# A change to a kernel

A Trainium2 kernel in raw Bass. Each change is traced through the code before it is run; then its result is given, and at the end why.

## The inputs

From the reference program:

~~~python
D_MODEL = 1024
BATCH = 1
SEQ = 256
DEPTH = 2
N_MIXERS = 2
CONV_WIDTH = 31
SSM_GROUP = 16
SSM_GROUPS = D_MODEL // SSM_GROUP
SSM_STATE = 64
DT_MIN = 1e-3
DT_MAX = 1e-1
D_FF_DENSE = 2816
N_EXPERTS = 8
TOP_K = 2
D_FF_EXPERT = 3584
NORM_EPS = 1e-6
N_CONV_LAYERS = (DEPTH + 1) // 2
N_SSM_LAYERS = DEPTH // 2
kernel_name = "hybrid_conformer_s5_moe_adaln"
F32 = jnp.float32
~~~

The reference program's inputs, by name, type and shape:

~~~text
x: float32 [1, 256, 1024]
c: float32 [1, 1024]
mod_w: float32 [2, 1024, 6144]
mod_b: float32 [2, 6144]
norm1_g: float32 [2, 1024]
norm2_g: float32 [2, 1024]
conv_w_pw1: float32 [1, 1024, 2048]
conv_b_pw1: float32 [1, 2048]
conv_w_dw: float32 [1, 31, 1024]
conv_b_dw: float32 [1, 1024]
conv_ln_g: float32 [1, 1024]
conv_ln_b: float32 [1, 1024]
conv_w_pw2: float32 [1, 1024, 1024]
conv_b_pw2: float32 [1, 1024]
ssm_a_re: float32 [1, 64, 64]
ssm_a_im: float32 [1, 64, 64]
ssm_log_dt: float32 [1, 64]
ssm_b_re: float32 [1, 64, 64, 16]
ssm_b_im: float32 [1, 64, 64, 16]
ssm_c_re: float32 [1, 64, 16, 64]
ssm_c_im: float32 [1, 64, 16, 64]
ssm_d: float32 [1, 1024]
ssm_w_glu: float32 [1, 1024, 2048]
ssm_b_glu: float32 [1, 2048]
ffn_w_gate: float32 [1, 1024, 2816]
ffn_w_up: float32 [1, 1024, 2816]
ffn_w_down: float32 [1, 2816, 1024]
moe_w_router: float32 [1, 1024, 8]
moe_b_router: float32 [1, 8]
moe_w_gate: float32 [1, 8, 1024, 3584]
moe_w_up: float32 [1, 8, 1024, 3584]
moe_w_down: float32 [1, 8, 3584, 1024]
final_norm_g: float32 [1024]
~~~

## The kernel

This version passes the check below. Parts that the changes do not touch are left out, as marked.

~~~python
from contextlib import ExitStack
import numpy as np
import concourse.bass as bass
from concourse import mybir
F32 = mybir.dt.float32
F32R = mybir.dt.float32r
I32 = mybir.dt.int32
ACT = mybir.ActivationFunctionType
ALU = mybir.AluOpType
AX = mybir.AxisListType
P = 128
D, T, DEPTH = 1024, 256, 2
KC = D // P
TB = T // P
# ... lines 15 to 21 left out
H = T // 2
NG = 8
FD, FE, NE = 2816, 3584, 8
# ... lines 25 to 54 left out
WHERE = {(k, i): n for n, (k, i) in enumerate(STREAM)}
# ... lines 56 to 61 left out
    kind, i = STREAM[n]
# ... lines 63 to 75 left out
UNIT = {x: n for n, x in enumerate(UNITS)}
def unit_used(u):
    kind, i, k = UNITS[u]
    return {"pw2": ("pw2_done", 4 * i + 2 * k + 2), "gu": ("gu_done", 2 * i + k + 1),
            "down": ("down_used", 2 * i + 2), "glu": ("pair_done", KC + 2 * i + k + 1)}[kind]
FT = FE // 512
def expert_halves():
    out = []
    for j in range(FT):
        out += [("G", j, h) for h in range(2)] + [("U", j, h) for h in range(2)]
        if j >= 2:
            out += [("D", j - 2, h) for h in range(2)]
    return out + [("D", j, h) for j in (FT - 2, FT - 1) for h in range(2)]
HALVES = expert_halves()
NH = len(HALVES)
AT = {x: n for n, x in enumerate(HALVES)}
RAW_SLOTS = 14
HI_SLOTS, LO_SLOTS = 3, 2
assert NH % RAW_SLOTS == 0 and NH % HI_SLOTS == 0 and NH % LO_SLOTS == 0
HW = 2048
T_AFTER = {AT[("U", j + 1, 1)]: j for j in range(FT - 1)}
T_AFTER[AT[("D", FT - 3, 1)]] = FT - 1
NCOMB = 2 * TB
COMB_AFTER = {AT[("U", m, 1)]: m for m in range(NCOMB)}
COMB_SLOTS = list(COMB_AFTER)
SEL_T_AFTER = AT[("U", 4, 1)]
GATHER_AFTER = {AT[("D", FT - 3, 1)]: 0, AT[("D", FT - 2, 1)]: 1}
SMALLS = 3
MAX_NARROW = NE + 3
MAX_ROWS = NE + 4
TAIL = 64
TINY = 32
NARROWS = NE - 2 - SMALLS
COPY_AFTER = {AT[(kind, j, 1)]: (kind, j) for kind in "GU" for j in range(FT)}
FOLD_AFTER = {AT[("U", j, 1)] + 2: j for j in range(FT)}
NEXT_GATHER_AFTER = {AT[("U", 4, 0)] - 2: 0, AT[("U", 5, 0)] - 2: 1}
FIRST_GATES_AFTER = AT[("G", 6, 0)]
assert not set(NEXT_GATHER_AFTER) & set(FOLD_AFTER)
RING_SLOTS, FIRST_SLOTS = 9, 12
SMALL_COLS = ((0, TAIL), (TAIL, TAIL + TINY), (TAIL + TINY, P))
COL_TILES = [(n, c) for n, (a, b) in enumerate(SMALL_COLS) for c in range(a, b, 32)]
HALF_TILES = [(n, c) for n in range(2) for c in range(n * TAIL, (n + 1) * TAIL, 32)]
def trio_groups():
    out = []
    for j in range(FT):
        out += [("U", j), ("G", j)]
        if j:
            out.append(("D", j - 1))
    return out + [("D", FT - 1)]
LEAD, CLOSE = 3, 3
GROUP_FREE = (2, 6, 10, 13)
def mixed_units():
    groups = [[("trio", kind, j, h) for h in range(2)] for kind, j in trio_groups()]
    both = [("wide", "UG", j, h) for j in range(FT) for h in range(2)]
    down = [("wide", "D", j, h) for j in range(FT) for h in range(2)]
# ... lines 131 to 133 left out
    for n, unit in enumerate(both):
# ... lines 135 to 137 left out
    for n, unit in enumerate(down):
# ... lines 139 to 141 left out
    assert len(groups) == CLOSE
# ... lines 143 to 145 left out
MIXED = mixed_units()
NU = len(MIXED)
AT_MIXED = {x: u for u, x in enumerate(MIXED)}
def mixed_loads():
    out = []
    for u, (of, kind, j, h) in enumerate(MIXED):
        if of == "trio":
            out += [(u, 1 + n, kind, j, h) for n in range(SMALLS)]
# ... lines 154 to 156 left out
LOADS = mixed_loads()
NQ = len(LOADS)
assert NQ == (SMALLS + 1) * NH
FIRST_LOAD = {}
for _q, _x in enumerate(LOADS):
    FIRST_LOAD.setdefault(_x[0], _q)
WIDE_LOADS = [q for q, x in enumerate(LOADS) if x[1] == 0]
WIDE_NO = {q: w for w, q in enumerate(WIDE_LOADS)}
WIDE_FIRST = AT_MIXED[("wide", "UG", 0, 0)]
WIDE_LAST = AT_MIXED[("wide", "D", FT - 1, 1)]
TAIL_GATHER_AT = AT_MIXED[("trio", "U", 0, 1)]
COMBINE_AT = AT_MIXED[("trio", "G", 0, 1)]
WIDE_SCATTER_AT = WIDE_LAST + 2
TRIO_G_END = {AT_MIXED[("trio", "G", j, 1)]: j for j in range(FT)}
# ... lines 171 to 177 stand in the diff
for _u, _j in WIDE_T.items():
    assert _u < AT_MIXED[("wide", "D", _j, 0)]
    assert _j == FT - 1 or _u < AT_MIXED[("wide", "UG", _j + 1, 0)]
def load_slot(q):
    return q if q < FIRST_SLOTS else (q - FIRST_SLOTS) % RING_SLOTS
def load_before(q):
    return max(r for r in range(q) if load_slot(r) == load_slot(q))
def load_count(i, q):
    uses = sum(load_slot(r) == load_slot(q) for r in range(q + 1))
    return ((i + 1) * (NH // RAW_SLOTS) + uses) * 16
for _u, _j in WIDE_END.items():
    assert _u > max(x[0] for x in LOADS[:FIRST_SLOTS])
def silu_at(j):
    return 4 * j + 1
def tail_copy_at(j):
    return 4 * j + 2
def high_at(j):
    return 4 * j + 3
def tail_silu_at(j):
    return 4 * j + 4
# ... lines 198 to 203 left out
FIRST_UNITS, FIRST_TURNS, FIRST_COPIES, FIRST_ROWS, FIRST_SUMS = NH, FT, 2 * FT, 2, NCOMB
FIRST_MADE, FIRST_USED, FIRST_COPIED = 1 + TB, 1, 3
SEL_TAIL, SEL_SMALL = FIRST_MADE + TB, FIRST_MADE + TB + SMALLS * TB
GATE_WIDE = SEL_SMALL + 2 * TB
GATE_SMALL = GATE_WIDE + SMALLS * TB
XB_COPIED, GATE_W_COPIED, GATE_S_COPIED = 3, 4, 5
SU, SG, SD = 3, 1, (5, 4)
WU, WG, WT, TR = 0, 2, 7, 6
OUT_MAIN, OUT_TAIL = (WU, WG), (WT, TR)
SUM_BANKS = (WU, WT, WG, TR)
LAST_BANKS = (WU, WG) + SD
FIN_SLOT = load_slot(NQ - RING_SLOTS)
assert FIN_SLOT + 1 < RING_SLOTS
MAGIC = 1.5 * 2.0 ** 23
LOG2E = 1.4426950408889634
LN2_HI, LN2_LO = 0.693359375, -2.12194440e-4
TWO_PI = [6.28125, 0.0019350051879882812, 3.0199159819567e-7]
EXP_COEF = [1.0 / 5040, 1.0 / 720, 1.0 / 120, 1.0 / 24, 1.0 / 6, 0.5, 1.0]
ROWS = {}
for _tile, _names in enumerate([
        [("mod_b", 96)],
# ... lines 225 to 234 left out
def trunk(nc, x, c, mod_w, mod_b, norm1_g, norm2_g, w_pw1, b_pw1, w_dw, b_dw, ln_g, ln_b, w_pw2,
          b_pw2, a_re, a_im, log_dt, b_re, b_im, c_re, c_im, ssm_d, w_glu, b_glu, w_gate, w_up,
          w_down, w_router, b_router, e_gate, e_up, e_down, final_g, out):
    ctx = ExitStack()
    with ctx:
# ... lines 240 to 242 left out
        def sem(name):
            return ctx.enter_context(nc.semaphore(name))
        KB = 1024
        ring = at("ring", [P, RAW_SLOTS * HW], 0)
# ... lines 247 to 249 left out
        bbT = [at(f"bbT_{n}", [P, KC, P], LOW + 4 * KB * n) for n, _ in enumerate("ri")]
        cT = [at(f"cT_{n}", [P, KC, P], LOW + 8 * KB + 4 * KB * n) for n, _ in enumerate("ri")]
# ... lines 252 to 262 left out
        B = 112 * KB
        x_tok = at("x_tok", [P, TB, D], B)
# ... lines 265 to 278 left out
        part = at("part", [P, 4, H], B + 41 * KB)
# ... lines 280 to 283 left out
        whi = at("whi", [P, HI_SLOTS, HW], B, F32R)
        wlo = at("wlo", [P, LO_SLOTS, HW], B + 24 * KB, F32R)
        acc = at("acc", [P, TB, D], B + 40 * KB)
        sq_late = at("sq_late", [P, KC, T], B + 40 * KB)
        y_tok = at("y_tok", [P, TB, D], B + 48 * KB)
        g2_row = at("g2_row", [P, D], B + 56 * KB)
        y_exp = at("y_exp", [P, D], B + 60 * KB)
        yx_lo = at("yx_lo", [P, D], B + 60 * KB, F32R)
        fin_g = at("fin_g", [P, D], FIN_SLOT * HW * 4)
        fin_sq = at("fin_sq", [P, NCOMB, 512], (FIN_SLOT + 1) * HW * 4)
# ... lines 294 to 340 left out
        hhW = [at(f"hhW_{j}", [P, 4, P], hidden(2 * j), F32R) for j in range(FT)]
        hlW = [at(f"hlW_{j}", [P, 4, P], hidden(2 * j + 1), F32R) for j in range(FT)]
        hb = [at(f"hb_{j}", [P, 4, TAIL], 88 * KB + KB * j) for j in range(FT)]
# ... lines 344 to 353 left out
        hs = at("hs", [P, 2, 4, P], 184 * KB)
        selTS = at("selTS", [P, T], 188 * KB)
        selTW = at("selTW", [P, 2 * T], M + 1024)
        five = at("five", [P, SMALLS + 1, 4], M + 3072)
# ... lines 358 to 369 left out
        psum = [ctx.enter_context(nc.psum_tensor(f"bank{n}", [P, 512], F32)) for n in range(8)]
# ... lines 371 to 379 left out
        def early(n, parts):
            s = slot_of(n)
            return ring[:, s * 4096:(s + 1) * 4096].rearrange("p (k n) -> p k n", k=parts)
        def unit_views(u):
# ... lines 384 to 386 left out
            if kind == "down":
                w, lo = (t[:, s * 4096:s * 4096 + 2048].rearrange("p (k g n) -> p k g n", k=2, g=2)
                         for t in (ring, ring_lo))
                return w, lo, hi.rearrange("p (k g n) -> p k g n", k=2, g=2)
            w, lo = (t[:, s * 4096:(s + 1) * 4096].rearrange("p (k n) -> p k n", k=KC)
                     for t in (ring, ring_lo))
# ... lines 393 to 432 left out
            sem(n) for n in ("log_done", "rank_done", "mask_ready", "diag_ready", "g2_done"))
        logT_ready, logit_t = sem("logT_ready"), sem("logit_t")
        tok_t, tok_c, exp2_in, exp2 = sem("tok_t"), sem("tok_c"), sem("exp2_in"), sem("exp2")
        items_ready, g2row_ready = sem("items_ready"), sem("g2row_ready")
        picks_made, picks_used, picks_copied = sem("picks_made"), sem("picks_used"), sem("picks_copied")
        unit_done = sem("unit_done")
# ... lines 439 to 445 stand in the diff
            sem(n) for n in ("s_ready", "he_ready", "t_done", "hh_ready", "hl_ready"))
        yx_ready, comb_done, comb_used = (sem(n) for n in ("yx_ready", "comb_done", "comb_used"))
        sel_ready, sel_t, selT_ready = (sem(n) for n in ("sel_ready", "sel_t", "selT_ready"))
        yxh_ready, yxl_ready = sem("yxh_ready"), sem("yxl_ready")
        gath_done, xh_ready, xl_ready = sem("gath_done"), sem("xh_ready"), sem("xl_ready")
        fin_var, fin_std, fin_ready = (sem(n) for n in ("fin_var", "fin_std", "fin_ready"))
# ... lines 452 to 461 left out
        def mc(l, v, kc=None):
            a = modc[:, l * 6 + v, :]
            return a if kc is None else a[:, kc:kc + 1]
# ... lines 465 to 488 left out
        def load_rows(eng, names):
            for name in names:
                tile, r, k = ROWS[name]
                dst = ldt_rows[r:r + k, 0:2] if name == "log_dt" else rows[r:r + k, tile, :]
                eng.dma_start(dst, row_srcs[name]).then_inc(rows_in, 16)
        @block.sync
        def _(sp):
            sp.dma_start(x_tok[:, 0, :], x[0, 0:P, :]).then_inc(x_in, 16)
            load_rows(sp, ROW_NAMES[1::2])
            for n, (kind, i) in enumerate(STREAM):
                prev = n - EARLY_SLOTS
                if n == WHERE[("pw1", 0)] + 1:
                    for n, w in enumerate((b_re, b_im)):
                        sp.dma_start(braw[n][:, :, :], w[0].rearrange("g s c -> (g s) c").rearrange("(i p) c -> p i c", p=P)).then_inc(s5b_in, 16)
                    for n, w in enumerate((c_re, c_im)):
                        sp.dma_start(craw[n][:, :, :], w[0].rearrange("g c s -> (g c) s").rearrange("(k p) s -> p k s", p=P)).then_inc(s5c_in, 16)
                if prev >= 0:
                    name, count = consumed(prev)
                    sp.wait_ge(CONSUMED[name], count)
                a = arr[slot_of(n)]
                if kind == "mod":
                    (l, v), h = MOD_ORDER[i // 2], i % 2
                    src = mod_w[l, :, v * D + h * 512:v * D + (h + 1) * 512]
                    sp.dma_start(early(n, KC), src.rearrange("(k p) n -> p k n", p=P)).then_inc(a, 16)
                elif kind in ("pw1", "glu"):
                    w = w_pw1 if kind == "pw1" else w_glu
                    for g in range(2):
                        src = w[0, :, g * D + i * 256:g * D + (i + 1) * 256]
                        sp.dma_start(early(n, KC)[:, :, g * 256:(g + 1) * 256],
                                     src.rearrange("(k p) n -> p k n", p=P)).then_inc(a, 16)
                elif kind == "gu":
                    for g, w in enumerate((w_gate, w_up)):
                        src = w[0, :, i * 256:(i + 1) * 256]
                        sp.dma_start(early(n, KC)[:, :, g * 256:(g + 1) * 256],
                                     src.rearrange("(k p) n -> p k n", p=P)).then_inc(a, 16)
                elif kind == "pw2":
                    src = w_pw2[0, :, i * 512:(i + 1) * 512]
                    sp.dma_start(early(n, KC), src.rearrange("(k p) n -> p k n", p=P)).then_inc(a, 16)
                else:
                    src = w_down[0, i * 256:(i + 1) * 256, :]
                    sp.dma_start(early(n, 4)[:, 0:2, :], src.rearrange("(k p) n -> p k n", p=P)).then_inc(a, 16)
            def half(e, kind, j, h, s):
                e1 = bass.ds(e, 1)
                if kind == "D":
                    src = e_down[0, e1, j * 512 + h * 256:j * 512 + (h + 1) * 256, :]
                    src = src.rearrange("e (k p) n -> p (e k) n", p=P)
                    dst = ring[:, s * HW:(s + 1) * HW].rearrange("p (k n) -> p k n", k=2)
                else:
                    w = e_gate if kind == "G" else e_up
                    src = w[0, e1, h * 512:(h + 1) * 512, j * 512:(j + 1) * 512]
# ... lines 539 to 544 stand in the diff
                if n < 2 * EARLY_SLOTS and n % 2 == 0:
                    m = len(STREAM) - EARLY_SLOTS + n // 2
                    name, count = consumed(m)
                    sp.wait_ge(CONSUMED[name], count)
                half(0, *HALVES[n], n)
            sp.wait_ge(items_ready, 1)
            wide = sp.value_load(counts_i[0:1, 1:2], min_val=0, max_val=1)
            with sp.If(wide > 0):
                for n in range(RAW_SLOTS, NH):
                    sp.wait_ge(unit_done, n - RAW_SLOTS + 1)
                    half(0, *HALVES[n], n % RAW_SLOTS)
                sp.wait_ge(items_ready, 2)
                for i in range(NARROWS):
                    e = sp.value_load(order_i[0:1, i + 1:i + 2], min_val=0, max_val=NE - 1)
                    for n in range(NH):
                        if i == 0 and n < RAW_SLOTS:
                            sp.wait_ge(unit_done, NH - RAW_SLOTS + n + 1)
                        else:
                            sp.wait_ge(lo_ready, i * NH + (n - RAW_SLOTS + 1))
                        half(e, *HALVES[n], n % RAW_SLOTS)
                row = NARROWS + 1
                who = [sp.value_load(order_i[0:1, row + k:row + k + 1], min_val=0, max_val=NE - 1) for k in range(SMALLS + 1)]
                for q, (u, o, kind, j, h) in enumerate(LOADS):
                    if q < FIRST_SLOTS:
# ... lines 569 to 575 stand in the diff
                for n in range(RAW_SLOTS, NH):
                    sp.wait_ge(lo_ready, n - RAW_SLOTS + 1)
                    half(0, *HALVES[n], n % RAW_SLOTS)
                sp.wait_ge(items_ready, 2)
                narrow = sp.value_load(counts_i[0:1, 0:1], min_val=NE, max_val=MAX_NARROW)
                with sp.Fori(1, narrow) as i:
                    e = sp.value_load(order_i[0:1, bass.ds(i, 1)], min_val=0, max_val=NE - 1)
                    for n in range(NH):
                        sp.wait_ge(lo_ready, i * NH + (n - RAW_SLOTS + 1))
                        half(e, *HALVES[n], n % RAW_SLOTS)
                sp.wait_ge(lo_ready, narrow * NH)
                final_gain()
            for m in range(NCOMB):
                tb, h = m // 2, m % 2
                sp.wait_ge(fin_ready, m + 1)
                sp.dma_start(out[0, tb * P:(tb + 1) * P, h * 512:(h + 1) * 512],
                             acc[:, tb, h * 512:(h + 1) * 512]).then_inc(out_done, 16)
            sp.wait_ge(out_done, 16 * NCOMB)
        @block.gpsimd
        def _(pool):
# ... lines 596 to 607 left out
            def b_parts(fr, fi):
                for t, (f, w) in enumerate(((fr, 0), (fi, 1), (fr, 1), (fi, 0))):
                    pool.tensor_tensor(btmp[t][:, :, :], sp5[:, f, :].unsqueeze(2).broadcast_to([P, TILES, GC]),
                                       braw[w][:, :, :], ALU.mult).then_inc(weighed, 1)
            def b_blocks(weights, adds, blocks):
                pool.wait_ge(weighed, weights)
                pool.wait_ge(tapsum_ready, adds)
                for g in range(2):
                    pr, cr = slice(64 * g, 64 * g + 64), slice(GC * g, GC * g + GC)
                    pool.tensor_tensor(bblk[0][pr, :, cr], btmp[0][pr, :, :], btmp[1][pr, :, :], ALU.subtract).then_inc(blk_ready, 1)
                    blocks += 1
                    pool.wait_ge(blk_ready, blocks)
                    pool.tensor_tensor(bblk[1][pr, :, cr], btmp[2][pr, :, :], btmp[3][pr, :, :], ALU.add).then_inc(blk_ready, 1)
                    blocks += 1
                    pool.wait_ge(blk_ready, blocks)
# ... lines 623 to 659 left out
            for n, i in enumerate(S5_TABLE_ORDER):
# ... lines 661 to 678 left out
                if n == 22:
                    pool.wait_ge(dt_ready, 1)
                    pool.wait_ge(tab_ready, n - 2)
                    for qq in range(4):
                        rq = slice(32 * qq, 32 * qq + 32)
# ... lines 684 to 701 left out
            for g in range(NG):
# ... lines 703 to 705 left out
                for c2, (t0, t1, op) in enumerate(((tc, ts, ALU.subtract), (ts, tc, ALU.add))):
# ... lines 707 to 714 left out
                    pool.tensor_tensor(part[:, :, :], t1, xi, ALU.mult).then_inc(part_ready, 1)
                    parts += 2
                    pool.wait_ge(part_ready, parts)
                    pool.tensor_tensor(s, s, part[:, :, :], op).then_inc(prod_p, 1)
# ... lines 719 to 725 left out
        def _(act):
# ... lines 727 to 742 left out
            def square(kc, src, dst, ready, count):
                act.wait_ge(ready, count)
                act.activation(dst[:, kc, :], src[:, kc, :], ACT.Square).then_inc(sq_ready, 1)
# ... lines 746 to 748 left out
            def split_hi(u):
                t = WHERE[UNITS[u][:2]]
                act.wait_ge(arr[slot_of(t)], arrived_count(t))
                if u >= 2:
                    name, count = unit_used(u - 2)
                    act.wait_ge(CONSUMED[name], count)
                w, _, hi = unit_views(u)
                act.activation(hi, w, ACT.Copy).then_inc(ehi_ready, 1)
            def y_split_hi(dst, g, ready, count):
                act.wait_ge(ready, count)
                act.activation(dst[:, 4 * g:4 * g + 4, :], yT[:, 4 * g:4 * g + 4, :], ACT.Copy).then_inc(yhi_ready, 1)
# ... lines 760 to 766 left out
            def mod_copy(m):
                act.wait_ge(mod_part, m + 1)
                bank, _, dst = mod_place(m)
                if m >= 2:
                    act.wait_ge(mod_sum, m - 1)
                act.activation(dst, bank[:, :].rearrange("p (a n) -> p a n", a=2), ACT.Copy).then_inc(mod_acc, 1)
# ... lines 773 to 775 left out
            def s5_copies(ns):
                for n in ns:
                    act.wait_ge(blk_t, n + 1)
                    src = psum[3 + 3 * (n % 2)][:, :].rearrange("p (k s) -> p k s", k=4)
                    dst = (abT + cT + bbT)[n // 2][:, (n % 2) * 4:(n % 2) * 4 + 4, :]
                    act.activation(dst, src, ACT.Copy).then_inc(blk_c, 1)
# ... lines 782 to 921 left out
            for n in range(8):
# ... lines 923 to 927 left out
                dst = (acc if n < 4 else y_tok)[:, (n // 2) % 2, (n % 2) * 512:(n % 2) * 512 + 512]
                act.activation(dst, src, ACT.Copy).then_inc(tok_c, 1)
            act.wait_ge(exp2_in, 1)
            act.activation(rt[:, 4, :, 1], rt[:, 4, :, 0], ACT.Exp).then_inc(exp2, 1)
            def y_high(p, h):
                act.wait_ge(yx_ready, p * 2 + (h + 1))
                if h:
                    act.wait_ge(comb_done, p * NCOMB + 2)
                act.activation(yx_hi[:, :], y_exp[:, h * 512:(h + 1) * 512], ACT.Copy).then_inc(yxh_ready, 1)
            def narrow_item(i, p=None, lead=0):
                first = p is None and not lead
                for n in range(NH):
                    s = n % RAW_SLOTS
                    act.wait_ge(raw_in[s], ((i + lead) * (NH // RAW_SLOTS) + (n // RAW_SLOTS + 1)) * 16)
# ... lines 942 to 948 left out
                    if n - 3 in T_AFTER:
                        j = T_AFTER[n - 3]
                        act.wait_ge(t_done, i * FT + j + 1)
# ... lines 952 to 971 left out
            def first_item():
# ... lines 973 to 976 left out
                for n in range(NH):
                    if n in COPY_AFTER:
                        kind, j = COPY_AFTER[n]
                        g = "GU".index(kind)
                        act.wait_ge(unit_done, n + 1)
                        if j >= 2:
                            act.wait_ge(trio_t, j - 1)
                        act.activation(ug0[:, j % 2, g, :], psum[2 * g + j % 2][:, :], ACT.Copy).then_inc(trio_x, 1)
# ... lines 985 to 1002 left out
            def wide_high(w, i):
                q = WIDE_LOADS[w]
                s = load_slot(q)
                act.wait_ge(raw_in[s], load_count(i, q))
# ... lines 1007 to 1011 left out
                act.activation(whi[:, w % HI_SLOTS, :], ring[:, s * HW:(s + 1) * HW], ACT.Copy).then_inc(whi_ready, 1)
# ... lines 1013 to 1016 left out
            def act_wide_end(u, j):
                act.wait_ge(wlo_used, WIDE_NO[FIRST_LOAD[u]] + 2)
# ... lines 1019 to 1021 left out
                act.wait_ge(unit_done, FIRST_UNITS + u + 1)
# ... lines 1023 to 1033 left out
            def act_trio_gate(u, m):
                act.wait_ge(unit_done, FIRST_UNITS + u + 1)
# ... lines 1036 to 1038 left out
            def act_trio_turned(m):
                act.wait_ge(trio_t, FIRST_TURNS + m + 1)
                if m >= 2:
                    act.wait_ge(unit_done, FIRST_UNITS + AT_MIXED[("trio", "D", m - 2, 1)] + 1)
                act.activation(hs[:, m % 2, :, :], psum[SG][:, :].rearrange("p (k s) -> p k s", k=4), ACT.Copy).then_inc(trio_x, 1)
# ... lines 1044 to 1099 left out
        def _(v):
# ... lines 1101 to 1148 left out
            def variance(k):
                v.wait_ge(sum_ready, k + 2 if k else 1)
                v.tensor_scalar(nrm[:, 0, :], psum[7][:, 0:T], 1.0 / D, EPS, ALU.mult, ALU.add).then_inc(var_ready, 1)
# ... lines 1152 to 1171 left out
            def scaled(dst, src):
                for kc in range(KC):
                    v.tensor_tensor(dst[:, kc, :], src[:, kc, :], nrm[:, 1, :], ALU.mult).then_inc(raw_ready, 1)
# ... lines 1175 to 1245 left out
            def mod_copy(m):
# ... lines 1247 to 1249 left out
                bank, _, dst = mod_place(m)
                v.tensor_copy(dst, bank[:, :].rearrange("p (a n) -> p a n", a=2)).then_inc(mod_acc, 1)
# ... lines 1252 to 1412 left out
            small, part = rt[:, 9, 0, :], rt[:, 9, 1, :]
            upto, uptotiny, first, three = rt[:, 3, 0, :], rt[:, 3, 1, :], rt[:, 4, 0, :], rt[:, 4, 1, :]
# ... lines 1415 to 1418 left out
            row = iota_s[:, 0:MAX_ROWS].unsqueeze(2).broadcast_to([P, MAX_ROWS, NE])
# ... lines 1420 to 1506 left out
            def combined(p, m, bank, done):
                h, tb = m // 2, m % 2
                v.wait_ge(comb_done, p * NCOMB + m + 1)
                a = acc[:, tb, h * 512:(h + 1) * 512]
                v.scalar_tensor_tensor(a, bank[:, :], now[:, 2 + tb:3 + tb], a, ALU.mult, ALU.add).then_inc(done, 1)
            def narrow_item(i, p=None, lead=0):
                first = p is None and not lead
                for n in range(NH):
# ... lines 1515 to 1526 left out
                    if n == 1 and p is not None:
                        evac_y(i)
                    if n == 3 and p is not None:
                        y_low(p, 0)
                    if n == COMB_SLOTS[1] + 4 and p is not None:
                        y_low(p, 1)
                    if n >= 2 and n - 2 in COMB_AFTER and p is not None:
                        combined(p, COMB_AFTER[n - 2], psum[7], comb_used)
                    if n == 1 and lead and p is None:
                        first_rows_out()
                    if n >= 2 and n - 2 in COMB_AFTER and lead and p is None:
                        first_added(COMB_AFTER[n - 2])
                    if n >= 3 and HALVES[n - 3][0] == "U" and HALVES[n - 3][2] == 1:
                        j = HALVES[n - 3][1]
                        v.wait_ge(s_ready, i * FT + j + 1)
                        v.tensor_tensor(hid_e[:, :], silu_g[:, :], psum[2 + j % 2][:, :], ALU.mult).then_inc(he_ready, 1)
                    if n - 3 in T_AFTER:
                        j = T_AFTER[n - 3]
                        v.wait_ge(hh_ready, i * FT + j + 1)
# ... lines 1546 to 1548 left out
                    if n == AT[("G", 4, 0)]:
                        if first:
                            v.wait_ge(items_ready, 2)
                        elif p is not None:
                            v.wait_ge(comb_used, p * NCOMB + NCOMB)
                        for k in range(2):
                            item = items[:, i + lead + k, :] if lead else items[:, bass.ds(i + k, 1), :].rearrange("p a k -> p (a k)")
# ... lines 1556 to 1562 left out
                    if g is not None:
# ... lines 1564 to 1567 left out
            def first_rows_out():
                v.wait_ge(unit_done, FIRST_UNITS)
                for h in range(2):
                    rows_ = slice(64 * h, 64 * h + 64)
                    v.tensor_tensor(y_exp[rows_, h * 512:(h + 1) * 512], psum[4 + h][rows_, :],
                                    g2_row[rows_, h * 512:(h + 1) * 512], ALU.mult).then_inc(part_y, 1)
            def first_added(m):
                h, tb = m // 2, m % 2
                v.wait_ge(part_comb, m + 1)
# ... lines 1577 to 1606 left out
            def last_combined(p):
                for m in range(NCOMB):
                    combined(p, m, psum[LAST_BANKS[m]], acc_half)
            def wide_low(w, i):
                s = load_slot(WIDE_LOADS[w])
# ... lines 1612 to 1616 left out
                v.tensor_tensor(wlo[:, w % LO_SLOTS, :], ring[:, s * HW:(s + 1) * HW],
                                whi[:, w % HI_SLOTS, :].bitcast(F32), ALU.subtract).then_inc(wlo_ready, 1)
            def unit_low(u, i):
                if u < NU and MIXED[u][0] == "wide":
                    for n in range(len(MIXED[u][1])):
                        wide_low(WIDE_NO[FIRST_LOAD[u] + n], i)
# ... lines 1623 to 1638 left out
                v.tensor_tensor(hid_s[:, :], sil_s[:, :], psum[SU][:, :], ALU.mult).then_inc(trio_h, 1)
            def wide_rows_out():
                v.wait_ge(unit_done, FIRST_UNITS + WIDE_LAST + 1)
                for h in range(2):
                    for n, banks in enumerate((OUT_MAIN, OUT_TAIL)):
                        v.tensor_tensor(yW[:, 2 * h + n, :], psum[banks[h]][:, :], g2_row[:, h * 512:(h + 1) * 512],
# ... lines 1645 to 1651 stand in the diff
                if u in TRIO_G_END:
                    dve_trio_gate(TRIO_G_END[u])
                if u in WIDE_END:
                    dve_wide_end(WIDE_END[u])
                if u in WIDE_T:
                    dve_wide_turned(WIDE_T[u])
                if u == COMBINE_AT:
# ... lines 1659 to 1661 left out
            def mixed_item(i):
# ... lines 1663 to 1667 left out
                v.tensor_copy(five[:, :, :], items[:, i + 1:i + 2 + SMALLS, :]).then_inc(five_now, 1)
                v.wait_ge(five_now, 1)
                for e, (a, b) in enumerate(SMALL_COLS):
# ... lines 1671 to 1679 left out
                for e, (a, b) in enumerate(SMALL_COLS):
# ... lines 1681 to 1685 left out
                for u in range(NU):
# ... lines 1687 to 1690 left out
            def fin_variance(tb):
                v.wait_ge(act_own, 2 * TILES + 3 + tb)
                v.scalar_tensor_tensor(fin[:, 3, tb:tb + 1], fin[:, 1, tb:tb + 1], 1.0 / D, fin[:, 2, tb:tb + 1],
# ... lines 1694 to 1706 left out
            def finished(sources):
                v.wait_ge(act_own, 2 * TILES + TB)
                link(v.tensor_scalar(fin[:, 2, :], fin[:, 0, :], 1.0 / D, EPS, ALU.mult, ALU.add))
# ... lines 1710 to 1726 left out
            with v.Else():
# ... lines 1728 to 1734 left out
                finished([acc[:, m % 2, m // 2 * 512:m // 2 * 512 + 512] for m in range(NCOMB)])
        @block.tensor
        def _(pe):
# ... lines 1738 to 1740 left out
            for n, k in enumerate(ROW_TILES):
# ... lines 1742 to 1761 left out
            def last_sums(k, count, src):
                pe.wait_ge(sq_total, k)
                mm(psum[7][:, 0:T], ones[:, :], nrm[:, 1, :], start=True, stop=False)
                pe.wait_ge(sq_ready, count)
                mm(psum[7][:, 0:T], ones[:, :], src[:, KC - 1, :], start=False, stop=True).then_inc(sum_ready, 1)
            def first_products(outs, high, fresh, one_bank, between=None):
                for h in range(2):
                    pe.wait_ge(yhi_ready, fresh + h + 1)
                    for n, (out, u, k) in enumerate(outs):
# ... lines 1771 to 1874 left out
            def mod_sums(m):
                _, bank, part = mod_place(m)
# ... lines 1877 to 2087 left out
            def product(i, n, p=None, lead=0):
                first = p is None and not lead
# ... lines 2090 to 2092 left out
                if kind == "D":
                    if h == 0:
                        pe.wait_ge(hl_ready, i * FT + j + 1)
                        if j == 0 and p is not None:
                            pe.wait_ge(yx_ready, p * 2 + 2)
                        elif j == 0 and lead:
                            pe.wait_ge(part_y, FIRST_ROWS)
# ... lines 2100 to 2126 left out
            def narrow_item(i, p=None, lead=0):
                for n in range(NH):
                    product(i, n, p, lead)
                    if n in COMB_AFTER and p is not None:
                        m = COMB_AFTER[n]
                        if m:
                            pe.wait_ge(comb_used, p * NCOMB + m)
# ... lines 2134 to 2136 left out
                    if n == SEL_T_AFTER:
                        if p is not None:
                            pe.wait_ge(comb_used, p * NCOMB + NCOMB)
# ... lines 2140 to 2152 left out
                    if n in T_AFTER:
                        j = T_AFTER[n]
                        pe.wait_ge(he_ready, i * FT + j + 1)
                        if j:
                            pe.wait_ge(hl_ready, i * FT + j)
# ... lines 2158 to 2160 left out
            def first_product(n):
# ... lines 2162 to 2164 left out
                pe.wait_ge(raw_in[s], (n // RAW_SLOTS + 1) * 16)
# ... lines 2166 to 2179 left out
                ins.then_inc(unit_done, 1)
            def first_fold(j):
                pe.wait_ge(trio_x, 2 * j + 2)
# ... lines 2183 to 2191 left out
            def first_scatter(m):
                h, tb = m // 2, m % 2
                rows_ = slice(64 * h, 64 * h + 64)
# ... lines 2195 to 2198 left out
                pe.wait_ge(part_y, h + 1)
                mm(psum[7][:, :], selT0[rows_, tb * P:(tb + 1) * P], y_exp[rows_, h * 512:(h + 1) * 512],
                   start=True, stop=True).then_inc(part_comb, 1)
# ... lines 2202 to 2217 left out
            def last_combine(i, p):
                pe.wait_ge(selT_ready, i)
                for m in range(NCOMB):
                    combine(p, m, psum[LAST_BANKS[m]], (yx_hi, yx_hi2)[m // 2])
            def weights(q):
                s = load_slot(q)
                return ring[:, s * HW:(s + 1) * HW]
            def wide_main(u, i, j, h):
                w = WIDE_NO[FIRST_LOAD[u]]
                for n, bank in enumerate((WU, WG)):
                    pe.wait_ge(whi_ready, w + n + 1)
                    if u == WIDE_FIRST and n == 0:
# ... lines 2230 to 2240 left out
                for n, bank in enumerate((WU, WG)):
# ... lines 2242 to 2248 left out
            def wide_tail(u, j, h):
                q = FIRST_LOAD[u]
                if u == WIDE_FIRST:
                    pe.wait_ge(picks_copied, FIRST_COPIED + GATE_W_COPIED)
                elif h == 0:
                    pe.wait_ge(wide_hid, tail_at(j - 1))
                for k in range(4):
                    for n, c in HALF_TILES:
                        ins = mm(psum[WT][c:c + 32, :], xb[:, 4 * h + k, c - n * TAIL:c - n * TAIL + 32],
                                 weights(q + n)[:, k * 512:(k + 1) * 512], start=h == 0 and k == 0, stop=h == 1 and k == 3)
                ins.then_inc(unit_done, 1)
            def wide_down(u, j, h):
                w, q = WIDE_NO[FIRST_LOAD[u]], FIRST_LOAD[u]
                hi, lo = whi[:, w % HI_SLOTS, :], wlo[:, w % LO_SLOTS, :]
                opens, closes = j == 0 and h == 0, j == FT - 1 and h == 1
                pe.wait_ge(whi_ready, w + 1)
                if opens:
                    pe.wait_ge(wide_hid, tail_at(FT - 1))
                at_ = [(s, c, c * D + s * 512) for s in range(2) for c in range(2)]
                for n, (s, c, o) in enumerate(at_):
                    mm(psum[OUT_MAIN[s]][:, :], hhW[j][:, 2 * h + c, :], hi[:, o:o + 512], start=opens and c == 0, stop=False)
                    if n == len(at_) - 1:
# ... lines 2271 to 2273 left out
                for s, c, o in at_:
                    ins = mm(psum[OUT_MAIN[s]][:, :], hhW[j][:, 2 * h + c, :], lo[:, o:o + 512], start=False, stop=closes and c == 1)
                ins.then_inc(wlo_used, 1)
                for s in range(2):
                    for n, c in HALF_TILES:
                        ins = mm(psum[OUT_TAIL[s]][c:c + 32, :], hb[j][:, 2 * h + n, c - n * TAIL:c - n * TAIL + 32],
                                 weights(q)[:, n * D + s * 512:n * D + s * 512 + 512], start=opens, stop=closes)
                ins.then_inc(unit_done, 1)
            def trio_product(u, i, kind, j, h):
                q = FIRST_LOAD[u]
                for n in range(SMALLS):
                    pe.wait_ge(raw_in[load_slot(q + n)], load_count(i, q + n))
                if kind == "U" and j == 0:
                    pe.wait_ge(picks_copied, FIRST_COPIED + h + 1)
                if h == 0:
                    if kind == "D":
                        pe.wait_ge(trio_x, FIRST_COPIES + j + 1)
                        if j == 0:
                            pe.wait_ge(acc_half, FIRST_SUMS + NCOMB)
                    elif j and kind == "U":
                        pe.wait_ge(trio_h, FIRST_TURNS + j)
                    elif j:
                        pe.wait_ge(trio_x, FIRST_COPIES + j)
                if kind == "D":
                    for s in range(2):
                        for c in range(2):
# ... lines 2300 to 2316 stand in the diff
                for k in range(4):
                    ins = nc.tensor.transpose(psum[SG][:, k * P:(k + 1) * P], hid_s[:, k * P:(k + 1) * P], ident[:, :])
                ins.then_inc(trio_t, 1)
            def wide_turn(j):
                pe.wait_ge(wide_hid, product_at(j))
                if j:
# ... lines 2323 to 2332 left out
            def small_gather():
                pe.wait_ge(picks_made, SEL_SMALL)
                for n, bank in enumerate((WU, WG)):
# ... lines 2336 to 2348 left out
            def gate_transposes(i):
# ... lines 2350 to 2356 left out
                pe.wait_ge(hl_ready, i * FT)
# ... lines 2358 to 2360 left out
            def wide_scatter():
                for m in range(NCOMB):
                    h, tb = m // 2, m % 2
                    bank = psum[SUM_BANKS[m]]
                    pe.wait_ge(part_y, FIRST_ROWS + 2 * h + 2)
                    mm(bank[:, :], ident[:, :], acc[:, tb, h * 512:(h + 1) * 512], start=True, stop=False)
# ... lines 2367 to 2381 stand in the diff
                        wide_down(u, j, h)
                    else:
                        wide_main(u, i, j, h)
                        wide_tail(u, j, h)
                    if u == TAIL_GATHER_AT:
                        tail_gather(i)
                    if u == COMBINE_AT:
                        gate_transposes(i)
                        last_combine(i, i - 1)
                    if u in TRIO_T:
                        trio_turn(TRIO_T[u])
                    if u in WIDE_T:
# ... lines 2394 to 2400 stand in the diff
                first_item()
                for i in range(NARROWS):
                    narrow_item(i, i - 1 if i else None, 1)
                mixed_item(NARROWS)
            with pe.Else():
                narrow_item(0)
# ... lines 2407 to 2417 left out
def kernel(**inputs):
# ... lines 2419 to 2429 left out
    o = nc.dram_tensor("out_dram", (1, T, D), F32, kind="ExternalOutput").ap()
# ... lines 2431 to 2433 left out
~~~

## The check

Each version is built for the chip and then run in the instruction-level simulator with its race detector on. The run must end, and the outputs must be finite and agree with the reference within bounds. A version can fail by a data race, a semaphore race, a deadlock, NaN or inf, wrong values, a read of memory that it has not written, or a refusal by the build. The simulator fills memory that was never written with NaN and refuses most reads of bytes that still belong to an earlier tile. The race detector takes semaphore waits and drains, with what follows from them, as order. Queue order serves between TensorE's matmuls and transposes, except in the row-tile case below; on another engine it does not order a compute instruction's write after an earlier compute instruction's read, whatever the distance. It also counts as data races, when nothing orders them, two engines on one PSUM bank and 32-partition quadrant, reads included; two matmuls from different row tiles of one tiling mode into one bank and quadrant; and two Pool instructions in which different Q7 cores both read or both write the same 16 partitions, the cores being counted from each operand's start partition. A wait on an engine's compute instruction covers its earlier compute instructions. Most reads of SBUF or PSUM bytes last written under another tensor's name are refused, padding included.

## Change 1, to the kernel above

~~~diff
--- before.py
+++ after.py
@@ -171,7 +171,8 @@
 WIDE_END = {AT_MIXED[("wide", "UG", j, 1)]: j for j in range(FT)}
 TRIO_T = {u + 1: j for u, j in TRIO_G_END.items()}
 WIDE_T = {u + 2: j for u, j in WIDE_END.items()}
-assert COMBINE_AT < WIDE_FIRST and WIDE_SCATTER_AT < NU - 1
+assert COMBINE_AT < WIDE_FIRST and max(WIDE_SCATTER_AT, *TRIO_T, *WIDE_T) < NU - 2
+assert [x[:3] for x in MIXED[NU - 2:]] == [("trio", "D", FT - 1)] * 2
 for _u, _j in TRIO_T.items():
     assert _u < AT_MIXED[("trio", "D", _j, 0)]
     assert _j == FT - 1 or _u < AT_MIXED[("trio", "G", _j + 1, 0)]
@@ -439,7 +440,7 @@
         whi_ready, wlo_ready, whi_used, wlo_used = (sem(n) for n in ("whi_ready", "wlo_ready", "whi_used", "wlo_used"))
         wide_rows, wide_hid, wide_t = sem("wide_rows"), sem("wide_hid"), sem("wide_t")
         trio_s, trio_h, trio_t, trio_x = (sem(n) for n in ("trio_s", "trio_h", "trio_t", "trio_x"))
-        five_now, trio_out, part_y, part_comb = (sem(n) for n in ("five_now", "trio_out", "part_y", "part_comb"))
+        five_now, part_y, part_comb = (sem(n) for n in ("five_now", "part_y", "part_comb"))
         raw_in = [sem(f"raw_in{n}") for n in range(RAW_SLOTS)]
         hi_ready, lo_ready, hi_used, lo_used = (sem(n) for n in ("hi_ready", "lo_ready", "hi_used", "lo_used"))
         s_ready, he_ready, t_done, hh_ready, hl_ready = (
@@ -539,6 +540,11 @@
                     src = src.rearrange("e (k p) n -> p (e k) n", p=P)
                     dst = ring[:, s * HW:(s + 1) * HW].rearrange("p (k n) -> p k n", k=4)
                 sp.dma_start(dst, src).then_inc(raw_in[s], 16)
+            def last_half(e, h, s, part):
+                rows_ = slice((FT - 1) * 512, FT * 512) if part is None else slice((FT - 1) * 512 + part * 256, (FT - 1) * 512 + (part + 1) * 256)
+                at_ = slice(s * HW, (s + 1) * HW) if part is None else slice(s * HW + part * 1024, s * HW + (part + 1) * 1024)
+                src = e_down[0, bass.ds(e, 1), rows_, h * 512:(h + 1) * 512].rearrange("e (k p) n -> p (e k) n", p=P)
+                sp.dma_start(ring[:, at_].rearrange("p (k n) -> p k n", n=512), src).then_inc(raw_in[s], 16)
             def final_gain():
                 sp.dma_start(fin_g[:, :], final_g.rearrange("(a n) -> a n", a=1).broadcast_to([P, D])).then_inc(fg_in, 16)
             for n in range(RAW_SLOTS):
@@ -569,7 +575,14 @@
                         sp.wait_ge(lo_ready, NARROWS * NH + (q + 1 - RAW_SLOTS))
                     else:
                         sp.wait_ge(unit_done, FIRST_UNITS + LOADS[load_before(q)][0] + 1)
-                    half(who[o], kind, j, h, load_slot(q))
+                    if u == NU - 2:
+                        last_half(who[o], h, load_slot(q), None)
+                    elif u == NU - 1:
+                        last_half(who[o], h, load_slot(q), 0)
+                    else:
+                        half(who[o], kind, j, h, load_slot(q))
+                for q in range(NQ - SMALLS, NQ):
+                    last_half(who[LOADS[q][1]], 1, load_slot(q), 1)
                 sp.wait_ge(unit_done, FIRST_UNITS + LOADS[max(q for q in range(NQ) if load_slot(q) == FIN_SLOT)][0] + 1)
                 final_gain()
             with sp.Else():
@@ -1645,7 +1658,7 @@
                                         ALU.mult).then_inc(part_y, 1)
             def trio_rows_out():
                 for h in range(2):
-                    v.wait_ge(trio_out, h + 1)
+                    v.wait_ge(unit_done, FIRST_UNITS + NU - 1 + h)
                     v.tensor_tensor(y_exp[:, h * 512:(h + 1) * 512], psum[SD[h]][:, :],
                                     g2_row[:, h * 512:(h + 1) * 512], ALU.mult).then_inc(part_y, 1)
             def dve_after(u, i):
@@ -2300,17 +2313,25 @@
                             o = c * D + s * 512
                             for n, t in COL_TILES:
                                 ins = mm(psum[SD[s]][t:t + 32, :], hs[:, j % 2, 2 * h + c, t:t + 32],
-                                         weights(q + n)[:, o:o + 512], start=j == 0 and h == 0 and c == 0,
-                                         stop=j == FT - 1 and h == 1 and c == 1)
-                        if u == NU - 1:
-                            ins.then_inc(trio_out, 1)
+                                         weights(q + n)[:, o:o + 512], start=j == 0 and h == 0 and c == 0, stop=False)
                 else:
                     bank = psum[SU if kind == "U" else SG]
                     for k in range(4):
                         for n, t in COL_TILES:
                             ins = mm(bank[t:t + 32, :], xs[:, 4 * h + k, t:t + 32],
                                      weights(q + n)[:, k * 512:(k + 1) * 512], start=h == 0 and k == 0, stop=h == 1 and k == 3)
-                if u < NU - 1:
+                ins.then_inc(unit_done, 1)
+            def last_down(u, i, s, blocks, second=0):
+                q = FIRST_LOAD[u]
+                for n in range(SMALLS):
+                    pe.wait_ge(raw_in[load_slot(q + n)], load_count(i, q + n) + second * 16)
+                if u == NU - 2:
+                    pe.wait_ge(trio_x, FIRST_COPIES + FT)
+                for k in blocks:
+                    for n, t in COL_TILES:
+                        ins = mm(psum[SD[s]][t:t + 32, :], hs[:, (FT - 1) % 2, k, t:t + 32],
+                                 weights(q + n)[:, k * 512:(k + 1) * 512], start=False, stop=k == 3)
+                if 3 in blocks:
                     ins.then_inc(unit_done, 1)
             def trio_turn(m):
                 pe.wait_ge(trio_h, FIRST_TURNS + m + 1)
@@ -2367,15 +2388,15 @@
                     for n in range(2):
                         mm(bank[:, :], selTW[:, (n * TB + tb) * P:(n * TB + tb + 1) * P], yW[:, 2 * h + n, :],
                            start=False, stop=False)
-            def trio_scatter():
-                for m in range(NCOMB):
-                    h, tb = m // 2, m % 2
-                    pe.wait_ge(part_y, FIRST_ROWS + NCOMB + h + 1)
+            def trio_scatter(h):
+                pe.wait_ge(part_y, FIRST_ROWS + NCOMB + h + 1)
+                for tb in range(TB):
+                    m = 2 * h + tb
                     mm(psum[SUM_BANKS[m]][:, :], selTS[:, tb * P:(tb + 1) * P], y_exp[:, h * 512:(h + 1) * 512],
                        start=False, stop=True).then_inc(part_comb, 1)
             def mixed_item(i):
                 small_gather()
-                for u, (of, kind, j, h) in enumerate(MIXED):
+                for u, (of, kind, j, h) in enumerate(MIXED[:NU - 2]):
                     if of == "trio":
                         trio_product(u, i, kind, j, h)
                     elif kind == "D":
@@ -2394,7 +2415,11 @@
                         wide_turn(WIDE_T[u])
                     if u == WIDE_SCATTER_AT:
                         wide_scatter()
-                trio_scatter()
+                last_down(NU - 2, i, 0, range(4))
+                last_down(NU - 1, i, 1, range(2))
+                trio_scatter(0)
+                last_down(NU - 1, i, 1, range(2, 4), 1)
+                trio_scatter(1)
             pe.wait_ge(items_ready, 1)
             wide = pe.value_load(counts_i[0:1, 1:2], min_val=0, max_val=1)
             with pe.If(wide > 0):
~~~

### Trace

1. The diff, hunk by hunk.
- Assertions: `WIDE_SCATTER_AT`, `TRIO_T` and `WIDE_T` must stay below NU - 2, and the last two `MIXED` units must be `("trio", "D", FT - 1)`.
- Semaphores: `trio_out` is removed.
- New `last_half`: DMA from `e_down` rows of block 6 and a 512-column half into a `ring` slot, whole or as one of two 1024-element parts, adding 16 to `raw_in[s]`.
- Sync load loop: unit NU-2 uses `last_half(..., None)`, unit NU-1 uses part 0. A trailing loop sends part 1 for the last three loads.
- `trio_rows_out`: waits on `unit_done` instead of `trio_out`.
- `trio_product`: `stop=False` for D, and `unit_done` always incremented. New `last_down` writes `psum[SD[s]]`, banks 5 and 4.
- `trio_scatter(h)`: one half per call, banks `SUM_BANKS` = 0, 7, 2, 6.
- `mixed_item` on TensorE: loop over `MIXED[:NU - 2]`, then a hand-written tail.

2. Assertions. `trio_groups()` ends U6, G6, D5, D6, so the last two units are D6 with h = 0 and 1. The end of G6 is NU-5, so its `TRIO_T` key is NU-4, which is below NU-2. CLOSE = 3 groups stand after the wide work. The merging lines are left out, but six trailing units put `WIDE_LAST` at NU-7, with `WIDE_SCATTER_AT` and the largest `WIDE_T` at NU-5. The bounds are consistent with that.

3. Does the new weight layout match the product? Whole load: rows 3072 to 3583 as `(k p)` give k = 4, columns h*512 onward, destination `p (k n)` with n = 512, so 2048 elements. `last_down` reads `weights(q + n)[:, k * 512:(k + 1) * 512]` against `hs[:, 0, k, ...]`. The old form paired `hs[..., 2 * h + c, ...]` with rows j*512 + h*256 + c*128, so k is the same row block. Unit NU-2 has h = 0 and s = 0; unit NU-1 has h = 1 and s = 1. Part 0 holds k = 0, 1 in elements 0 to 1023 and part 1 holds k = 2, 3 in 1024 to 2047. Shapes and arithmetic agree.

4. Does a new load overwrite a live slot? For q = NQ-3, NQ-2, NQ-1 the previous users are q-9 = NQ-12 to NQ-10, which is unit NU-4 if the last units are all trios. Before part 0 the queue waits for `FIRST_UNITS + LOADS[load_before(q)][0] + 1`. Part 1 goes to the same slots after all those waits, so both parts follow the earlier readers.

5. Accumulation. Units D0 to D5 leave both SD banks open. `last_down` uses `start=False`, so it adds where earlier matmuls set the bits. Bank 5 gets k = 0..3 in NU-2, and bank 4 gets k = 0, 1 then 2, 3. `stop=k == 3` closes each. All are full 128-row contractions on 32-column tiles, so no second row tile is involved.

6. `unit_done` counts. The loop gives NU-2 increments and `last_down(NU - 2)` one more. `last_down(NU - 1, i, 1, range(2))` gives none, since 3 is not in its blocks, and the second call gives one. So FIRST_UNITS + NU - 1 means bank 5 is final, and FIRST_UNITS + NU means bank 4 is final. `trio_rows_out` waits for exactly those values, with h = 0 reading bank 5 and h = 1 bank 4.

7. Can the new order lock up? TensorE stops in `trio_scatter(0)` for `part_y` of half 0. VectorE makes that after FIRST_UNITS + NU - 1, already posted by then. Part 1 of the loads does not depend on the scatter. No cycle shows in the printed lines. While VectorE reads bank 5, TensorE writes bank 4, so no bank is shared.

8. The final stage may now begin on banks 0 and 7 while unit NU-1 is still reading weights. `FIN_SLOT` is the slot of NQ-9, and `fin_sq` takes the next one, NQ-8. Both were last read in unit NU-3, before `trio_scatter(0)` on TensorE, where matmuls complete in program order. The last unit's slots are NQ-3 to NQ-1, which are different. The waits inside `finished` are partly left out.

9. Now `raw_in` in the last unit. Is the wait for part 0 met only by part 0? Take q = NQ-3, slot s, and C = `load_count(i, q)`, so the value before this load is C - 16. The sync queue runs `last_half(..., 0)` with `.then_inc(raw_in[s], 16)`, then the same for NQ-2 and NQ-1, then `last_half(who[LOADS[q][1]], 1, load_slot(q), 1)`, again with `.then_inc(raw_in[s], 16)`. Between the part 0 and part 1 issues for slot s there is no wait on `raw_in[s]` or on anything that follows from TensorE having seen part 0. The only waits in between are for the slots' previous users, in unit NU-4.
TensorE meanwhile waits `load_count(i, q + n) + second * 16`: C in the first call with `second=0`, C + 16 in the second. The full sum C + 16 is sound, because both DMAs must be in. The intermediate value C is not: both DMAs may be in flight, and 16 increments can come from a mixture of the two.

10. Does queue order rescue step 9? The Trainium skill's DMA page says a DMA's increment is made up of contributions from engines that finish independently, that DMAs on one queue are not FIFO in completion, and that two in flight on one semaphore can let an earlier count pass before the first has landed. The check's text likewise names queue order as serving between TensorE's matmuls and transposes, and names none for DMA increments. So the wait for C can be met by part 1's increments, and the k = 0, 1 matmuls could read elements 0 to 1023 not yet landed. The earlier use of `raw_in` differs: a slot is reloaded only after a consumer's count that follows the wait for the previous load, so one DMA at a time is in flight per slot. Unit NU-2 keeps that form with a single DMA per slot.

11. Weighing. Addresses, banks, unit counts and the tail's order hold on the printed lines. The one fault is the shared `raw_in[s]` for parts 0 and 1 of the last three loads with an intermediate wait at C. It stands whatever the timing, since nothing orders part 1's increment after TensorE's wait. Its primary form is a wait that different increments can meet; the unordered read of part 0's bytes is its consequence. In a run where DMAs happen to land in order, values would be right, so wrong numbers rank below. The forecast is a semaphore race on `raw_in` at the first `last_down(NU - 1, ...)` call.

Verdict before the run: it fails with a semaphore race (chance of passing: 13 in 100).

### Result

The version failed with a semaphore race.

~~~text
SemaphoreRace: PE (I-16036) waits for semaphore $216 raw_in0 >= 496, which can be met by SP (I-1791) (incremented it to 496) and also by SP (I-1808) (incremented it to 512): on hardware the wait may pass after either.
~~~

## Trying a fix

Step 9 found it: `raw_in0 >= 496` is the part 0 wait of `last_down`; I-1791 is part 0's load and I-1808 part 1's, both unordered on slot 0. Slots 1 and 2 repeat it. Part 1 needs its own semaphore, awaited only at the three loads' total, 48.

~~~diff
--- before.py
+++ after.py
@@ -442,4 +442,5 @@
         trio_s, trio_h, trio_t, trio_x = (sem(n) for n in ("trio_s", "trio_h", "trio_t", "trio_x"))
         five_now, part_y, part_comb = (sem(n) for n in ("five_now", "part_y", "part_comb"))
+        last_part_in = sem("last_part_in")
         raw_in = [sem(f"raw_in{n}") for n in range(RAW_SLOTS)]
         hi_ready, lo_ready, hi_used, lo_used = (sem(n) for n in ("hi_ready", "lo_ready", "hi_used", "lo_used"))
@@ -545,5 +546,5 @@
                 at_ = slice(s * HW, (s + 1) * HW) if part is None else slice(s * HW + part * 1024, s * HW + (part + 1) * 1024)
                 src = e_down[0, bass.ds(e, 1), rows_, h * 512:(h + 1) * 512].rearrange("e (k p) n -> p (e k) n", p=P)
-                sp.dma_start(ring[:, at_].rearrange("p (k n) -> p k n", n=512), src).then_inc(raw_in[s], 16)
+                sp.dma_start(ring[:, at_].rearrange("p (k n) -> p k n", n=512), src).then_inc(last_part_in if part == 1 else raw_in[s], 16)
             def final_gain():
                 sp.dma_start(fin_g[:, :], final_g.rearrange("(a n) -> a n", a=1).broadcast_to([P, D])).then_inc(fg_in, 16)
@@ -2325,5 +2326,7 @@
                 q = FIRST_LOAD[u]
                 for n in range(SMALLS):
-                    pe.wait_ge(raw_in[load_slot(q + n)], load_count(i, q + n) + second * 16)
+                    pe.wait_ge(raw_in[load_slot(q + n)], load_count(i, q + n))
+                if second:
+                    pe.wait_ge(last_part_in, SMALLS * 16)
                 if u == NU - 2:
                     pe.wait_ge(trio_x, FIRST_COPIES + FT)
~~~

Part 0 is then the last increment of `raw_in[s]`, and 48 on `last_part_in` needs all three part 1 loads, so neither wait has a second way to be met. The semaphore takes the place of the removed `trio_out`, so the total matches the passing kernel. The main risk is a fault hidden behind the first, in the left-out final stage, which now likely starts while TensorE still works on the last half. Chance of passing: 86 in 100.

The patched version passed the check.

The run confirms the repair in the check's simulator; the patched version was not run on a chip. It cures the fault: all three part 0 waits keep one possible source. It adds no sync-queue wait and costs one semaphore.

"Part 1 needs its own semaphore" is too narrow: issuing part 1 only after TensorE has passed the part 0 waits would also do. The forecast's remark on the final stage guessed at left-out lines.

## Why change 1 failed

A wait for an intermediate count of DMA increments is sound only if every increment it does not count is ordered after the wait, or after the increments it does count. The rule fits the message and the Trainium skill's DMA page, which reports stale reads in one test program on trn2; a chip could read stale weights here. Before the change each slot had one load in flight, its reload held behind its last reader.

The trace in hindsight. The forecast of the failing version was right. Step 9 decided it: both parts add to `raw_in[s]`, and the wait at C lies between. Step 10 supplied the skill page's rule.

Step 2 is false in "the largest `WIDE_T` at NU-5": the assertion `_u < AT_MIXED[("wide", "D", _j, 0)]` puts it before the last wide D pair, so below NU-7 by the step's own placing of `WIDE_LAST`. The bound still holds.

Step 2 rested partly on left-out merging lines, and step 8 left part of `finished` open. The patched version's pass showed no second fault there in the simulator. The stale read of part 0 that steps 10 and 11 draw as a consequence was not reported separately.

To carry over. When one DMA into a buffer slot is split into two that add to the same semaphore, check that the consumer's wait for the first has been passed, or the first has completed, before the second is issued. Otherwise only the full sum is a safe count to wait for, and an earlier wait calls for a separate semaphore.
